# A change to a kernel

A Trainium2 kernel in Tile. Each change is traced through the code before it is run; then its result is given, and at the end why.

## The inputs

From the reference program:

~~~python
D_MODEL = 1024
BATCH = 1
SEQ = 512
DEPTH = 1
N_META = 16
EPS = 1e-6
DA_HEADS = 4
DA_HEAD_DIM = 64
DA_V_DIM = 2 * DA_HEAD_DIM
DA_WIDTH = DA_HEADS * DA_V_DIM
ROPE_THETA = 500000.0
ROPE_DIM = DA_HEAD_DIM // 4
Q_BLOCK = 128
GLA_HEADS = 4
GLA_DK = 64
GLA_DV = 128
GLA_WIDTH = GLA_HEADS * GLA_DV
GLA_GATE_RANK = 16
GLA_TAU = 16.0
GLA_CHUNK = 64
MIX_WIDTH = DA_WIDTH + GLA_WIDTH
IN_SIZES = (DA_HEADS * 2 * DA_HEAD_DIM, DA_HEADS * 2 * DA_HEAD_DIM, DA_WIDTH, GLA_HEADS * GLA_DK, GLA_HEADS * GLA_DK, GLA_WIDTH, GLA_WIDTH, GLA_GATE_RANK, GLA_GATE_RANK)
IN_WIDTH = sum(IN_SIZES)
PEER_HEADS = 8
PEER_NKEYS = 128
PEER_EXPERTS = PEER_NKEYS * PEER_NKEYS
PEER_KEY_DIM = 128
PEER_TOPK = 16
PEER_BLOCK = 256
kernel_name = 'hymba_diffattn_gla_peer_encoder'
_drawn_inputs = setup_inputs
def setup_inputs(seed: int = 0) -> dict:
    key = jax.random.key(seed)
    ks = jax.random.split(key, 24)
    nrm = lambda k, shape, s: jax.random.normal(k, shape, jnp.float32) * s
    gain = lambda k, shape: 1.0 + 0.02 * jax.random.normal(k, shape, jnp.float32)
    return {
        'x': nrm(ks[0], (BATCH, SEQ, D_MODEL), 1.0),
        'meta_tokens': nrm(ks[1], (N_META, D_MODEL), 1.0),
        'ln1_w': gain(ks[2], (DEPTH, D_MODEL)),
        'w_in': nrm(ks[3], (DEPTH, D_MODEL, IN_WIDTH), D_MODEL ** -0.5),
        'da_lambda_q1': nrm(ks[4], (DEPTH, DA_HEAD_DIM), 0.1),
        'da_lambda_k1': nrm(ks[5], (DEPTH, DA_HEAD_DIM), 0.1),
        'da_lambda_q2': nrm(ks[6], (DEPTH, DA_HEAD_DIM), 0.1),
        'da_lambda_k2': nrm(ks[7], (DEPTH, DA_HEAD_DIM), 0.1),
        'da_subln_w': gain(ks[8], (DEPTH, DA_V_DIM)),
        'gla_gate_w2_f': nrm(ks[9], (DEPTH, GLA_GATE_RANK, GLA_HEADS * GLA_DK), GLA_GATE_RANK ** -0.5),
        'gla_gate_b_f': nrm(ks[10], (DEPTH, GLA_HEADS * GLA_DK), 0.1),
        'gla_gate_w2_b': nrm(ks[11], (DEPTH, GLA_GATE_RANK, GLA_HEADS * GLA_DK), GLA_GATE_RANK ** -0.5),
        'gla_gate_b_b': nrm(ks[12], (DEPTH, GLA_HEADS * GLA_DK), 0.1),
        'gla_norm_w': gain(ks[13], (DEPTH, GLA_DV)),
        'w_out': nrm(ks[14], (DEPTH, MIX_WIDTH, D_MODEL), MIX_WIDTH ** -0.5),
        'ln2_w': gain(ks[15], (DEPTH, D_MODEL)),
        'peer_w_q': nrm(ks[16], (DEPTH, D_MODEL, PEER_HEADS * 2 * PEER_KEY_DIM), D_MODEL ** -0.5),
        'peer_sub_keys': nrm(ks[17], (DEPTH, PEER_HEADS, 2, PEER_NKEYS, PEER_KEY_DIM), PEER_KEY_DIM ** -0.5),
        'peer_u': nrm(ks[18], (DEPTH, PEER_EXPERTS, D_MODEL), D_MODEL ** -0.5),
        'peer_v': nrm(ks[19], (DEPTH, PEER_EXPERTS, D_MODEL), PEER_HEADS ** -0.5),
        'final_norm_w': gain(ks[20], (D_MODEL,)),
    }
def setup_inputs(seed=0):
    import zlib
    import numpy as np
    out = dict(_drawn_inputs(seed))
    spreads = {}
    factors = {'da_subln_w': 31.382,
     'gla_gate_b_f': 2.972,
     'gla_gate_b_b': 3.164,
     'gla_norm_w': 44.652,
     'final_norm_w': 25.839,
     'ln2_w': 18.465}
    for name, (base, spread) in spreads.items():
        noise = np.random.default_rng([zlib.crc32(name.encode()), seed]).standard_normal(out[name].shape)
        drawn = base * np.exp(spread * noise) if base else spread * noise
        out[name] = jnp.asarray(drawn.astype(out[name].dtype))
    for name, factor in factors.items():
        out[name] = (out[name] * factor).astype(out[name].dtype)
    return out
~~~

## The kernel

This version passes the check below. Parts that the changes do not touch are left out, as marked.

~~~python
import math
from contextlib import ExitStack
import numpy as np
import concourse.bass as bass
import concourse.tile as tile
from concourse import mybir
F32 = mybir.dt.float32
F32R = mybir.dt.float32r
F16 = mybir.dt.float16
BF = mybir.dt.bfloat16
I32 = mybir.dt.int32
I16 = mybir.dt.int16
U32 = mybir.dt.uint32
AF = mybir.ActivationFunctionType
ALU = mybir.AluOpType
AX = mybir.AxisListType
ORDER_DEP = mybir.DependencyInfo(mybir.DependencyClass.NoSync, mybir.DependencyReason.DATA)
SYNC = mybir.DependencyInfo(mybir.DependencyClass.Sync, mybir.DependencyReason.DATA)
PSUM = bass.MemoryType.PSUM
DRAM = bass.MemoryType.DRAM
P = 128
D = 1024
KD = D // P
T = 512
NT = T // P
NM = 16
TM = T + NM
EPS = 1e-6
H = 4
LAM0 = 0.2
PH = 8
NK = 128
TOPK = 16
NE = NK * NK
LEVELS = [64, 32, 16, 8, 4, 2, 1]
ND = T - P
GS = 2.0 ** 14
SB = 3
AHEAD = 2
LAG = 3
GP = 0
GS0 = 12
C1 = 3.0
WB = 4
WL = 1
SC = 16
TK = 1, 1, 1, 1
RB = 2
PT = {'gemm': 'g', 'half': 'g', 'meta': 'p', 'fin': 'p', 'gate': 'p', 'pair': 'a', 'kn': 'a', 'state': 'a', 'go': 'a', 'wo': 'g', 'hs': 'a', 'nat': 'a'}
TBUF = {'e': 3, 'g': 6, 'q': 4, 'x': 2}
TMAP = {'aT': 'g', 'dg': 'g', 'dy': 'g', 'ef': 'e', 'garr': 'g', 'go': 'q', 'gy': 'q', 'kn': 'g', 'lga': 'g', 'lgm': 'g', 'pr': 'e', 'qx': 'g', 'rdst': 'x', 'rraw': 'q', 'rsh': 'q', 'rss': 'q', 'sT': 'g', 'sil': 'x', 'sq': 'g', 'sql': 'g', 'w2': 'g', 'xT': 'e', 'xr': 'g', 'zT': 'g'}
GA = 4
NSTG = 2
ET = 4
RI = 100
VS = 4
VR = 5
VG = 6
RA = 0.4
RV = 0.85
RUV = 2.75
LA = 56
NCAND = 80
TCA = {'schedule_with_timeline_sim': True}
ORDER = 'GGGxGGGGGGGkGGggvgqggukugguqugguuukuvgqgukqgwuwuuuwwwuuuww'
ATAG = 'a'
BTAG = '-p'
BL = 32
OB = 8
QI = 2
DN = 3
VL = 2
DM = 4
PF = 3, 13, 2
PG = 33, 49, 1
PU = 100
def _emit(ctx, tc, I, out):
    nc = tc.nc
    cst = ctx.enter_context(tc.tile_pool(name="cst", bufs=1))
    stm = ctx.enter_context(tc.tile_pool(name="stm", bufs=3))
    big = ctx.enter_context(tc.tile_pool(name="big", bufs=1))
    drm = ctx.enter_context(tc.tile_pool(name="drm", bufs=1, space=DRAM))
    psum = {}
    def bank(shape=(P, 512), tag="a"):
        pool, bufs = psum[tag]
        return pool.tile(list(shape), F32, name="bank" + tag, tag="bank" + tag, bufs=bufs)
    def load_c(name, shape, dt=F32):
        t_ = cst.tile(list(shape), dt, name=name)
        nc.sync.dma_start(out=t_, in_=I[name])
        return t_
    def load_b(name, n):
        t_ = cst.tile([P, n], F32, name=name)
        nc.sync.dma_start(out=t_, in_=I[name].to_broadcast([P, n]))
        return t_
    def fetch(src):
        raw = stm.tile([P, 1024], F32, name="raw", tag="raw", bufs=RB)
        nc.sync.dma_start(out=raw, in_=src)
        return raw
    def stream(src, bufs=SB, eng=None, raw=None):
        raw = fetch(src) if raw is None else raw
        hi = stm.tile([P, 1024], F32R, name="hi", tag="hi", bufs=bufs)
        nc.scalar.copy(hi, raw)
        lo = stm.tile([P, 1024], F32R, name="lo", tag="lo", bufs=bufs)
        (eng or nc.vector).tensor_sub(lo, raw, hi.bitcast(F32))
        return hi, lo
    plan, ready = [], []
    def nxt():
        while plan and len(ready) < AHEAD + 1:
            ready.append(stream(*plan.pop(0)))
        return ready.pop(0)
    def mm3(o, ah, al, bh, bl, start, stop):
        nc.tensor.matmul(o, lhsT=ah, rhs=bh, start=start, stop=False)
        nc.tensor.matmul(o, lhsT=ah, rhs=bl, start=False, stop=False)
        return nc.tensor.matmul(o, lhsT=al, rhs=bh, start=False, stop=stop)
    last = [None]
    def split(hi, lo, src, eng=None):
        last[0] = nc.scalar.copy(hi, src).ins.name
        (eng or nc.vector).tensor_sub(lo, src, hi.bitcast(F32))
    def rstd(dst, ss, n):
        ln = nc.scalar.activation(dst, ss, AF.Ln, scale=1.0 / n, bias=eps[:dst.shape[0]])
        nc.scalar.activation(dst, dst, AF.Exp, scale=-0.5)
        nc.vector.tensor_scalar(ss, ss, 1.0 / n, EPS, op0=ALU.mult, op1=ALU.add)
        nc.vector.tensor_mul(ss, ss, dst)
        nc.vector.scalar_tensor_tensor(ss, ss, -0.5, dst, op0=ALU.mult, op1=ALU.mult)
        nc.vector.scalar_tensor_tensor(dst, ss, 1.5, dst, op0=ALU.add, op1=ALU.mult)
        return ln.ins
    nc.scalar.preload_act_table_set("natural_log_exp_and_others")
    ident = cst.tile([P, P], F32, name="ident")
    eps = cst.tile([P, 1], F32, name="eps")
    nc.vector.memset(eps, EPS)
    hn0 = cst.tile([P, D], F32, name="hn0")
    acc0 = cst.tile([P, D], F32, name="acc0")
    ln2 = cst.tile([P, KD], F32, name="ln2")
    hrs = cst.tile([P, NT], F32, name="hrs")
    hrow = cst.tile([P, T], F32, name="hrow")
    io16 = cst.tile([P, TOPK], F32, name="io16")
    def half(name, tag, j, n):
        return big.tile([P, KD // 2, n], F32R, name=f"{name}{j}", tag=f"{tag}{j}")
    def halves(name, tag, n):
        ts = [half(name, tag, j, n) for j in range(2)]
        return lambda k: ts[k // 4][:, k % 4, :]
    act_hi, act_lo = halves("act_hi", "hi", TM), halves("act_lo", "lo", TM)
    hT_d = drm.tile([P, KD, ND], F32, name="hT_d")
    W_d = drm.tile([P, ND // BL, NK, BL], F32, name="W_d")
    A_d = drm.tile([P, NK, ND], F32, name="A_d")
    front = ExitStack()
    psf = ctx.enter_context(tc.tile_pool(name="psf", bufs=1, space=PSUM))
    psum.update(a=(psf, 4), g=(psf, 2), p=(psf, 2))
    f1 = front.enter_context(tc.tile_pool(name="f1", bufs=1))
    f2 = front.enter_context(tc.tile_pool(name="f2", bufs=2))
    def tz(name, shape, dt=F32):
        tag = "t" + TMAP[name]
        return f2.tile(list(shape), dt, name=name, tag=tag, bufs=TBUF[TMAP[name]])
    def fx(name, shape, tag, dt=F32):
        return f1.tile(list(shape), dt, name=name, tag=tag)
    def top16(a, ai, sc):
        nc.vector.max(a[:, 0:8], sc)
        nc.vector.max_index(ai[:, 0:8], a[:, 0:8], sc)
        nc.vector.match_replace(sc, a[:, 0:8], sc, -3.0e38)
        nc.vector.max(a[:, 8:16], sc)
        nc.vector.max_index(ai[:, 8:16], a[:, 8:16], sc)
    def topk2(a, b, sm, cand, tf, eq, zs):
        ts_ = tsv[:, b, 2 * a:2 * a + 2].rearrange("p t h c r -> p (t h) c r")
        ti_ = tiv[:, b, 2 * a:2 * a + 2].rearrange("p t h c r -> p (t h) c r")
        nc.vector.tensor_copy(tf, ti_)
        nc.vector.tensor_add(cand[:, :, 0:16], ts_[:, :, 1, :], ts_[:, :, 0, 0:1].to_broadcast([P, PH, 16]))
        nc.vector.tensor_add(cand[:, :, 16:72].rearrange("p h (a b) -> p h a b", b=8),
                             ts_[:, :, 1, None, 0:8].to_broadcast([P, PH, 7, 8]),
                             ts_[:, :, 0, 1:8, None].to_broadcast([P, PH, 7, 8]))
        nc.vector.tensor_add(cand[:, :, 72:80], ts_[:, :, 0, 8:16], ts_[:, :, 1, 0:1].to_broadcast([P, PH, 8]))
        bsv = sm("bsv")
        bp = sm("bp", U32)
        for h in range(PH):
            top16(bsv[:, h, :], bp[:, h, :], cand[:, h, :])
            if h % 4 == 3:
                yield
        gate = sm("gate")
        nc.vector.tensor_sub(gate, bsv, bsv[:, :, 0:1].to_broadcast([P, PH, TOPK]))
        g4 = gate.rearrange("p (t h) r -> p t (h r)", h=4)
        nc.vector.tensor_mul(g4, g4, hrs[:, 2 * a:2 * a + 2, None].to_broadcast([P, 2, 4 * TOPK]))
        nc.scalar.activation(gate, gate, AF.Exp)
        nc.vector.tensor_reduce(zs, gate, axis=AX.X, op=ALU.add)
        nc.vector.reciprocal(zs, zs)
        def th(v):
            return v.rearrange("p (t h) r -> p t h r", h=4)
        def dst(j):
            return sel[:, j, 2 * a:2 * a + 2, 4 * b:4 * b + 4, :]
        nc.vector.tensor_mul(dst(0), th(gate), th(zs[:, :, None].to_broadcast([P, PH, TOPK])))
        row = sm("row", U32)
        nc.vector.tensor_scalar(row, bp, 3, None, op0=ALU.logical_shift_right)
        nc.vector.tensor_scalar(bp, bp, 7, None, op0=ALU.bitwise_and)
        rf = sm("rf")
        cf = sm("cf")
        nc.vector.tensor_copy(rf, row)
        nc.vector.tensor_copy(cf, bp)
        t9 = sm("t9")
        nc.vector.scalar_tensor_tensor(t9, rf, 9.0, cf, op0=ALU.is_equal, op1=ALU.mult)
        t1 = sm("bsv")
        nc.vector.tensor_scalar(t1, rf, 1.0, 8.0, op0=ALU.is_equal, op1=ALU.mult)
        nc.vector.tensor_add(cf, cf, t1)
        nc.vector.tensor_sub(cf, cf, t9)
        nc.vector.tensor_scalar(rf, rf, -1.0, 0.0, op0=ALU.add, op1=ALU.max)
        nc.vector.tensor_add(rf, rf, t9)
        yield
        for j, pos in enumerate((rf, cf)):
            nc.vector.tensor_tensor(eq, pos[:, :, :, None].to_broadcast([P, PH, TOPK, TOPK]),
                                    io16[:, None, None, :].to_broadcast([P, PH, TOPK, TOPK]), op=ALU.is_equal)
            nc.vector.tensor_mul(eq, eq, tf[:, :, j, None, :].to_broadcast([P, PH, TOPK, TOPK]))
            nc.vector.tensor_add(eq[:, :, :, :8], eq[:, :, :, :8], eq[:, :, :, 8:])
            nc.vector.tensor_add(eq[:, :, :, :4], eq[:, :, :, :4], eq[:, :, :, 4:8])
            nc.vector.tensor_add(eq[:, :, :, :2], eq[:, :, :, :2], eq[:, :, :, 2:4])
            nc.vector.tensor_add(dst(1 + j), th(eq[:, :, :, 0]), th(eq[:, :, :, 1]))
            yield
    anchors = []
    GB = 32
    def gather(src, hk):
        r = gat[0]()
        g = nc.gpsimd.indirect_dma_start(out=r, out_offset=None, in_=src,
                                         in_offset=bass.IndirectOffsetOnAxis(ap=idx[:, hk:hk + 1], axis=0))
        if len(anchors) > 2:
            tc.add_manual_dep(g.ins, anchors[-3], SYNC, reason="pace")
        return r
    pend = []
    lag = [LAG]
    def use():
        half, hk, r = pend.pop(0)
        if half:
            nc.vector.scalar_tensor_tensor(acc0, r, sact[:, hk:hk + 1], acc0, op0=ALU.mult, op1=ALU.add)
            return
        nc.vector.tensor_tensor_reduce(r, r, hn0, scale=1.0, scalar=0.0, op0=ALU.mult, op1=ALU.add,
                                       accum_out=sact[:, hk:hk + 1])
        if hk % GB == GB - 1:
            w = slice(hk + 1 - GB, hk + 1)
            nc.scalar.activation(sact[:, w], sact[:, w], AF.Gelu)
            nc.vector.tensor_mul(sact[:, w], sact[:, w], gate0.rearrange("p h r -> p (h r)")[:, w])
    def flush():
        while pend:
            use()
    def sparse():
        for half in range(2):
            for hk in range(NK):
                if len(pend) > lag[0]:
                    use()
                pend.append((half, hk, gather(I["uv"[half]], hk)))
                yield
        flush()
    plan += [(I["win_n"][c],) for c in (4, 5)] + [(I["win_z"],)] + [(I["win_t"][c],) for c in (8, 10)]
    cnt = dict.fromkeys("vkqgGxuw", 0)
    for step in ORDER + "w" * (KD - ORDER.count("w")):
        n = cnt[step]
        cnt[step] += 1
        if step == "v":
            plan += [(I["win_n"][c],) for c in (2 * n, 2 * n + 1)]
        elif step in "kq":
            plan += [(I["win_t"][n + 4 * "kq".index(step)],)]
        elif step == "x":
            plan += [(I["win_t"][c],) for c in (9, 11)]
        elif step == "G" and n == 7:
            plan += [(I["win_n"][c],) for c in (8, 9)]
# ... lines 260 to 264 left out
    plan += [(I["wq"][c],) for c in range(16)]
    plan[:] = [(p_[0], SB, nc.gpsimd if PF[0] <= i < PF[1] and i % PF[2] == 0 or PG[0] <= i < PG[1] and i % PG[2] == 0 else None) for i, p_ in enumerate(plan)]
    ln1 = f1.tile([P, KD], F32, name="ln1")
    xT = [tz("xT", [P, 2, TM]) for _ in range(KD // 2)]
# ... lines 269 to 281 left out
    rsn = f1.tile([P, NT + 1], F32, name="rsn")
    nrs = f1.tile([P, NT + 1], F32, name="nrs")
    rsb = hn0[:, :TM]
    ss = f1.tile([P, NT + 1], F32, name="ss")
# ... lines 286 to 293 left out
    am = f1.tile([P, KD, 2, NM], F32R, name="am")
# ... lines 295 to 297 left out
    for t in range(NT + 1):
        r = P if t < NT else 2 * NM
        xt = xin[t // 2][:, t % 2, :] if t < NT else xin[2]
        nc.scalar.activation(xt[:r], xt[:r], AF.Square, accum_out=ss[:r, t:t + 1])
    rstd(rsn, ss, D)
    nc.vector.tensor_scalar(nrs, rsn, -1.0, None, op0=ALU.mult)
    def row_scale():
# ... lines 305 to 307 left out
        dm = f2.tile([NM, NM], F32, name="dm")
# ... lines 309 to 317 left out
    nc.sync.dma_start(out=ln2, in_=I["ln2"])
    nc.sync.dma_start(out=io16, in_=I["iota"][:, :TOPK].to_broadcast([P, TOPK]))
    ropc = fx("ropc", [P, TM], "ropc")
    nc.sync.dma_start(out=ropc, in_=I["ropc"])
# ... lines 322 to 325 left out
    def gemm_t(meta):
        hi, lo = nxt()
        hi = hi.rearrange("p (k m) -> p k m", m=P)
        lo = lo.rearrange("p (k m) -> p k m", m=P)
        res = []
        for w in ((slice(0, TM // 2), slice(TM // 2, TM)) if meta else (slice(0, T),)):
            b = bank(tag=PT["gemm"])[:, :w.stop - w.start]
            for k in range(KD):
                mm3(b, hi[:, k, :], lo[:, k, :], act_hi(k)[:, w], act_lo(k)[:, w], k == 0, k == KD - 1)
            res.append((w, b))
        return res
    def proj_rope(c, meta):
        n = TM if meta else T
        raw = tz("rraw", [P, TM])
        dst = tz("rdst", [P, TM])
        for w, b in gemm_t(meta):
            nc.scalar.copy(raw[:, w], b)
        rr = rrs[c % 2]
        for d in range(0, P, 64):
            nc.sync.dma_start(out=rr[d:d + 8, :n], in_=raw[d + 8:d + 16, :n])
            nc.sync.dma_start(out=rr[d + 8:d + 16, :n], in_=raw[d:d + 8, :n])
        nc.vector.tensor_mul(dst[:, :n], rr[:, :n], rops[:, :n])
        nc.gpsimd.tensor_mul(raw[:, :n], raw[:, :n], ropc[:, :n])
        nc.vector.tensor_add(dst[:, :n], dst[:, :n], raw[:, :n])
        st_ = [f2.tile([P, T], F32R, name=f"st{'qk'[meta]}{j}") for j in range(2)]
        lo = f2.tile([P, T], F32R, name="stl") if meta else tz("sql", [P, T], F32R)
        for j in range(2):
            r, x = slice(64 * j, 64 * j + 64), slice(64 - 64 * j, 128 - 64 * j)
            nc.scalar.copy(st_[j][r], dst[r, :T])
            nc.gpsimd.tensor_sub(lo[r], dst[r, :T], st_[j][r].bitcast(F32))
            nc.sync.dma_start(out=st_[j][x].bitcast(F32), in_=(st_[j] if meta else lo)[r].bitcast(F32))
        return dst, st_, lo
    def proj_mm(b, t, k, hi, lo):
        if t < NT:
            cols = slice(t * P, t * P + P)
            mm3(b[:, :256], act_hi(k)[:, cols], act_lo(k)[:, cols], hi, lo, k == 0, k == KD - 1)
            return
        for j, w_ in enumerate((hi, lo)):
            nc.tensor.matmul(b[:2 * NM, :256], lhsT=am[:, k].rearrange("p j m -> p (j m)"), rhs=w_, start=(k + j == 0),
                             stop=(k + j == KD))
    def proj_half(c0, n, evac):
        parts = [nxt() for c in range(2)]
        for t in range(n):
            r = P if t < NT else 2 * NM
            b = bank(tag=PT["half"])
            for k in range(KD):
                hi, lo = parts[k // 4]
                w = slice((k % 4) * 256, (k % 4) * 256 + 256)
                proj_mm(b, t, k, hi[:, w], lo[:, w])
            evac(t, r, b[:r, :256])
    lam4 = fx("lam4", [P, 4, 64], "S0")
    nc.sync.dma_start(out=lam4.rearrange("p a b -> p (a b)"), in_=I["lam"].to_broadcast([P, 256]))
    lsum = f1.tile([P, 2], F32, name="lsum")
    ljunk = fx("ljunk", [P, 64], "S1")
    for j in range(2):
        nc.vector.tensor_tensor_reduce(ljunk, lam4[:, 2 * j, :], lam4[:, 2 * j + 1, :], scale=1.0, scalar=0.0,
                                       op0=ALU.mult, op1=ALU.add, accum_out=lsum[:, j:j + 1])
    nc.scalar.activation(lsum, lsum, AF.Exp)
    nlam = f1.tile([P, 1], F32, name="nlam")
    nc.vector.tensor_sub(nlam, lsum[:, 1:2], lsum[:, 0:1])
    nc.vector.tensor_scalar(nlam, nlam, -LAM0, None, op0=ALU.add)
    subw = acc0[:, D - 2 * NM * KD - P:D - 2 * NM * KD]
    nc.sync.dma_start(out=subw, in_=I["subln"].to_broadcast([P, P]))
    nc.vector.tensor_scalar(subw, subw, 1.0 - LAM0, None, op0=ALU.mult)
    glan = f1.tile([P, P], F32, name="glan")
    nc.sync.dma_start(out=glan, in_=I["glan"].to_broadcast([P, P]))
    mixa = fx("mixa", [P, 4, T], "mixa")
    mixb = fx("mixb", [P, 4, T], "mixb")
    smeta = f1.tile([P, H, NT, 2, NM], F32, name="smeta")
    mxm = f1.tile([P, H, NT, 2], F32, name="mxm")
    def proj_k(h):
        dst, ks, kl = proj_rope(h, True)
        kb = f2.tile([P, 2 * NM], F32, name="kb")
        nc.gpsimd.memset(kb, 0.0)
        for c in range(2):
            nc.gpsimd.tensor_copy(kb[64 * c:64 * c + 64, c * NM:c * NM + NM], dst[64 * c:64 * c + 64, T:])
        return ks, kl, kb
    def proj_q(h, kb):
        dst, qs_, _ = proj_rope(4 + h, False)
        b = bank(tag=PT["meta"])
        nc.tensor.matmul(b[:2 * NM], lhsT=kb, rhs=dst[:, :T], start=True, stop=True)
        sT = tz("sT", [2 * NM, T])
        nc.scalar.copy(sT, b[:2 * NM])
# ... lines 409 to 412 left out
        nc.scalar.copy(smeta[:, h], b)
        nc.vector.tensor_reduce(mxm[:, h], smeta[:, h], axis=AX.X, op=ALU.max)
        nc.vector.tensor_scalar(mxm[:, h], mxm[:, h], -0.125, None, op0=ALU.mult)
        return qs_
    def attn_unit(qt, h, da, tag="a", tot="-"):
# ... lines 418 to 425 left out
        mx = f2.tile([P, 2], F32, name="mx", bufs=4)
        for c in range(2):
            nc.vector.tensor_reduce(mx[:, c:c + 1], s[c], axis=AX.X, op=ALU.max)
        nb = f2.tile([P, 2], F32, name="nb", bufs=4)
        nc.vector.scalar_tensor_tensor(nb, mx, -0.125, mxm[:, h, qt], op0=ALU.mult, op1=ALU.min)
        pr = tz("pr", [P, 2, TM + NM])
        z = f2.tile([P, 4], F32, name="zz", bufs=4)
        for c in range(2):
            nc.scalar.activation(pr[:, c, :T], s[c], AF.Exp, bias=nb[:, c:c + 1], scale=0.125,
                                 accum_out=z[:, c:c + 1])
            nc.scalar.activation(pr[:, c, T:].rearrange("p (j m) -> p j m", j=2), sm[:, c, None, :].to_broadcast([P, 2, NM]), AF.Exp, bias=nb[:, c:c + 1], scale=0.125,
                                 accum_out=z[:, 2 + c:3 + c])
        zt = f2.tile([P, 2], F32, name="zt", bufs=4)
        nc.vector.scalar_tensor_tensor(zt, z[:, 2:4], 0.5, z[:, 0:2], op0=ALU.mult, op1=ALU.add)
        rz = f2.tile([P, 2], F32, name="rz", bufs=4)
        nc.vector.reciprocal(rz, zt)
        sf = f2.tile([P, 1], F32, name="sf", bufs=4)
        nc.vector.scalar_tensor_tensor(sf, zt[:, 0:1], nlam, rz[:, 1:2], op0=ALU.mult, op1=ALU.mult)
        nc.vector.scalar_tensor_tensor(pr[:, 0, :], pr[:, 1, :], sf, pr[:, 0, :], op0=ALU.mult, op1=ALU.add)
        bt, bo = s if tot == "-" else (bank(tag=tot), bank(tag=tot))
        bt = bt.rearrange("p (t n) -> p t n", n=P)
        btm, bo = bo[:, :P], bo[:, P:2 * P]
# ... lines 448 to 451 left out
        aTm = f2.tile([2 * NM, P], F32, name="aTm", bufs=2)
        nc.scalar.copy(aT, bt)
        nc.vector.tensor_copy(aTm, btm[:2 * NM, :P])
        for t in range(NT + 1):
            nc.tensor.matmul(bo, lhsT=aT[:, t, :] if t < NT else aTm, rhs=vN[t][:P if t < NT else 2 * NM, h * P:(h + 1) * P],
                             start=(t == 0), stop=(t == NT))
        nc.scalar.activation(da[:, qt, :], bo, AF.Copy, scale=rz[:, 0:1])
    def attn_fin(h, da):
        ss = f2.tile([P, NT], F32, name="ss4a")
        y = tz("dy", [P, NT, P])
        for t in range(NT):
            nc.vector.tensor_tensor_reduce(y[:, t, :], da[:, t, :], da[:, t, :], scale=1.0, scalar=0.0,
                                           op0=ALU.mult, op1=ALU.add, accum_out=ss[:, t:t + 1])
        rs = f2.tile([P, NT], F32, name="rs4a")
        rstd(rs, ss, P)
# ... lines 467 to 475 left out
    gb = f1.tile([P, 4], F32, name="gb")
# ... lines 477 to 479 left out
    ones = f1.tile([P, P + 1], F32, name="ones")
    nc.vector.memset(ones, 1.0)
    def proj_gv(pair):
        gv = fx(f"gv{pair}", [P, NT + 1, 256], "gvs")
        def ev(t, r, b):
            nc.scalar.activation(gv[:r, t, :], b, AF.Copy, scale=rsn[:r, t:t + 1])
# ... lines 486 to 495 left out
        for t in range(NT + 1):
            r = P if t < NT else 2 * NM
            ev(t, r, bs[t][:r, :256])
        return gv
# ... lines 500 to 510 left out
    def proj_g(c, meta, scale, name):
        o = f1.tile([P, TM if meta else T], F32, name=name)
        for w, b in gemm_t(meta):
            nc.vector.scalar_tensor_tensor(o[:, w], b, scale, rsb[:, w], op0=ALU.mult, op1=ALU.mult)
        return o
# ... lines 516 to 519 left out
    def proj_gr(pair):
        gr = fx(f"gr{pair}", [P, NT, 256], "grs")
        def ev(t, r, b):
            e = tz("sil", [P, 2, 256])
            nc.scalar.activation(e[:, 0], b, AF.Exp, scale=nrs[:, t:t + 1])
            nc.scalar.activation(e[:, 1], b, AF.Copy, scale=nrs[:, t:t + 1])
            y = gr[:, t, :]
            nc.scalar.activation(y, e[:, 0], AF.Ln, bias=1.0)
            nc.scalar.activation(y, y, AF.Exp, scale=-1.0)
            nc.vector.tensor_scalar(e[:, 0], e[:, 0], 1.0, 1.0e30, op0=ALU.add, op1=ALU.min)
            nc.vector.tensor_mul(e[:, 0], e[:, 0], y)
            nc.vector.scalar_tensor_tensor(e[:, 0], e[:, 0], -2.0, y, op0=ALU.add, op1=ALU.mult)
            nc.vector.tensor_mul(e[:, 1], e[:, 0], e[:, 1])
            nc.gpsimd.tensor_mul(gr[:, t, :].rearrange("p (h v) -> p h v", h=2),
                                 e[:, 1].rearrange("p (h v) -> p h v", h=2), glan[:, None, :].to_broadcast([P, 2, P]))
        proj_half(8 + 2 * pair, NT, ev)
        return gr
    def log_gate(dr, pair, n0, n1, garr):
        n = n1 - n0
        b = bank(tag=PT["gate"])
        nc.tensor.matmul(b[:, :n], lhsT=w2[:, dr * 256 + pair * P:dr * 256 + pair * P + P], rhs=zT[:, n0:n1],
                         start=True, stop=True)
        bias = gb[:, dr * 2 + pair:dr * 2 + pair + 1]
        a = tz("lga", [P, T])
        nc.scalar.activation(a[:, :n], b[:, :n], AF.Abs, bias=bias)
        nc.scalar.activation(a[:, :n], a[:, :n], AF.Exp, scale=-1.0)
        nc.scalar.activation(a[:, :n], a[:, :n], AF.Ln, bias=1.0)
        m = tz("lgm", [P, T])
        nc.vector.tensor_scalar(m[:, :n], b[:, :n], bias, 0.0, op0=ALU.add, op1=ALU.min)
        c = max(1, n // P)
        w = n // c
# ... lines 551 to 553 left out
    def gla_pair(pair):
        pre = []
        for dr in range(2):
            g = tz("garr", [P, 4, P + 1])
            log_gate(dr, pair, 0, T, g)
            pf = f1.tile([P, 4, P + 1], F32, name=f"pre{dr}")
            for c in range(4):
                nc.vector.tensor_tensor_scan(pf[:, c, :], ones, g[:, c, :], 0.0, op0=ALU.mult, op1=ALU.add)
            pre.append(pf)
        Fi, Bi = pre
        gm = f2.tile([P, 1, NM + 1], F32, name="gm")
        log_gate(0, pair, T, TM, gm)
        Fm = f2.tile([P, NM + 1], F32, name="Fm")
        nc.vector.tensor_tensor_scan(Fm, ones[:, :NM + 1], gm[:, 0, :], 0.0, op0=ALU.mult, op1=ALU.add)
        AT = [fx(f"AT{hh}", [P, 4, P], f"AT{hh}") for hh in range(2)]
        def pairmm(q_, k_, hh):
            rows = slice(64 * hh, 64 * hh + 64)
            b = bank((P, 4, P), tag=PT["pair"])
            for c in range(4):
                cs = slice(c * P, (c + 1) * P)
                nc.tensor.matmul(b[:, c, :], lhsT=k_[rows, cs], rhs=q_[rows, cs], start=True, stop=True)
            return b
# ... lines 576 to 578 left out
        for li, s in enumerate(LEVELS):
            ef = tz("ef", [P, 2, T])
            nb = P // (2 * s)
            E = ef[:, 0, :].rearrange("p (c b w s) -> p c b w s", c=4, b=nb, w=2)
# ... lines 583 to 585 left out
            sh = [P, 4, nb, s]
            fm = vf[:, :, :, 0, s - 1:s].to_broadcast(sh)
            bm_ = vb[:, :, :, 1, 0:1].to_broadcast(sh)
            nc.vector.tensor_sub(E[:, :, :, 1, :], vf[:, :, :, 1, :], fm)
            nc.vector.tensor_sub(E[:, :, :, 0, :], bm_, vb[:, :, :, 0, :])
            nc.gpsimd.tensor_sub(Fv[:, :, :, 0, :], fm, vf[:, :, :, 0, :])
            nc.gpsimd.tensor_sub(Fv[:, :, :, 1, :], vb[:, :, :, 1, :], bm_)
            nc.scalar.activation(ef, ef, AF.Exp, scale=1.0 / 16.0)
            nc.vector.tensor_mul(ef[:, 0, :], ef[:, 0, :], gq[pair])
            nc.vector.tensor_mul(ef[:, 1, :], ef[:, 1, :], gk[pair][:, :T])
            for hh in range(2):
                b = pairmm(ef[:, 0, :], ef[:, 1, :], hh)
                nc.vector.copy_predicated(AT[hh], msk[:, li, None, :].to_broadcast([P, 4, P]), b)
            yield
        gv = proj_gv(pair) if pair else gv0
        gr = proj_gr(pair)
        yield
        qx, st = [], []
        for dr in range(2):
            A = pre[dr]
            ef = tz("ef", [P, 2, T])
            E = ef[:, 0, :].rearrange("p (c w) -> p c w", c=4)
            Fv = ef[:, 1, :].rearrange("p (c w) -> p c w", c=4)
            tot = A[:, :, P:].to_broadcast([P, 4, P])
            if dr == 0:
                nc.scalar.activation(E, A[:, :, 1:], AF.Exp, scale=1.0 / 16.0)
                nc.vector.tensor_sub(Fv, tot, A[:, :, 1:])
                nc.scalar.activation(Fv, Fv, AF.Exp, scale=1.0 / 16.0)
            else:
                nc.scalar.activation(Fv, A[:, :, :P], AF.Exp, scale=1.0 / 16.0)
                nc.vector.tensor_sub(E, tot, A[:, :, :P])
                nc.scalar.activation(E, E, AF.Exp, scale=1.0 / 16.0)
            dt = f2.tile([P, 4], F32, name="dtot")
            nc.scalar.activation(dt, A[:, :, P], AF.Exp, scale=1.0 / 16.0)
            q_ = tz("qx", [P, T])
            nc.vector.tensor_mul(q_, ef[:, 0, :], gq[pair])
# ... lines 622 to 628 left out
            S = fx(f"S{dr}", [P, 4, P], f"S{dr}")
            if dr == 0:
                em = f2.tile([P, 2, NM], F32, name="em")
                mb = [P, 2, NM]
                nc.vector.tensor_sub(em, Fm[:, None, NM:].to_broadcast(mb), Fm[:, None, 1:].to_broadcast(mb))
                nc.scalar.activation(em, em, AF.Exp, scale=1.0 / 16.0)
                nc.vector.tensor_mul(em, em, gk[pair][:, None, T:].to_broadcast(mb))
                bm2 = bank(tag=PT["state"])
                nc.tensor.transpose(out=bm2[:2 * NM, :P], in_=em.rearrange("p j m -> p (j m)"), identity=ident)
                kmn = f2.tile([2 * NM, P], F32, name="kmn")
# ... lines 639 to 644 left out
                order = [(0, 1), (1, 2), (2, 3)]
            else:
                order = [(3, 2), (2, 1), (1, 0)]
            for n_, (c, c1) in enumerate(order):
                b = bank(tag=PT["state"])
                nc.tensor.matmul(b[:, :256], lhsT=kn[:, c, :], rhs=gv[:, c, :], start=True, stop=True)
                for hh in range(2):
                    r = slice(64 * hh, 64 * hh + 64)
                    if dr == 1 and n_ == 0:
                        nc.vector.tensor_copy(S[r, c1, :], b[r, hh * P:hh * P + P])
                    else:
                        nc.vector.scalar_tensor_tensor(S[r, c1, :], S[r, c, :], dt[r, c:c + 1],
                                                       b[r, hh * P:hh * P + P], op0=ALU.mult, op1=ALU.add)
            st.append(S)
            yield
        for hh in range(2):
            h = pair * 2 + hh
# ... lines 662 to 673 left out
            ss = f2.tile([P, 4], F32, name="ss4")
            for c in range(4):
                nc.vector.tensor_tensor_reduce(y[:, c, :], go[:, c, :], go[:, c, :], scale=1.0, scalar=0.0,
                                               op0=ALU.mult, op1=ALU.add, accum_out=ss[:, c:c + 1])
            rs = f2.tile([P, 4], F32, name="rs4")
            rstd(rs, ss, P)
# ... lines 680 to 685 left out
            nc.scalar.copy(mixb[:, h, :], b.rearrange("p c n -> p (c n)"))
            yield
    vN = [f1.tile([P, 512], F32, name=f"vN{t}") for t in range(NT + 1)]
    def proj_v(hf):
        def evv(t, r, b):
            nc.scalar.activation(vN[t][:r, hf * 256:hf * 256 + 256], b, AF.Copy, scale=rsn[:r, t:t + 1])
        proj_half(2 * hf, NT + 1, evv)
# ... lines 693 to 695 left out
    def wo_pass(c, ks):
        if c % 2 == 0:
            wos[:] = nxt()
        b = bank(tag=PT["wo"])
        for j in range(4):
            w = slice(((c % 2) * 4 + j) * P, ((c % 2) * 4 + j + 1) * P)
            k = ks + j
            mm3(b, wos[0][:, w], wos[1][:, w], mix_hi[0](k), mix_lo[0](k), j == 0, j == 3)
        return b
    def wo_first(c):
        if c == 0:
            mix_hi.append(halves("mix_hi", "hi", T))
            mix_lo.append(halves("mix_lo", "lo", T))
            for k in range(4):
                split(mix_hi[0](4 + k), mix_lo[0](4 + k), mixb[:, k, :])
        xr = tz("xr", [P, T])
        nc.sync.dma_start(out=xr, in_=I["xT"][:, c, :T])
        b = wo_pass(c, 4)
        hc = fx(f"hT{c}", [P, T], ptag[c])
        nc.vector.tensor_add(hc, xr, b)
        hT.append(hc)
    qkv, kps, da = [], [], None
    cnt = dict.fromkeys("vkqgGxuw", 0)
    for step in ORDER:
# ... lines 720 to 737 left out
        else:
            if n % NT == 0:
                da = f2.tile([P, NT, P], F32, name="da")
# ... lines 741 to 748 left out
    def hg_split(c):
        j = c // 4
        if c % 4 == 0:
            hg[j] = [half(n, n[-2:], 1 - j, T) for n in ("hg_hi", "hg_lo")]
        hi, lo = (x[:, c % 4, :] for x in hg[j])
        nc.scalar.activation(hi, hT[c], AF.Copy, scale=ln2[:, c:c + 1])
        nc.vector.scalar_tensor_tensor(lo, hT[c], ln2[:, c:c + 1], hi.bitcast(F32), op0=ALU.mult, op1=ALU.subtract)
    def wo_post(c, b):
        hc = hT[c]
        nc.vector.tensor_add(hc, hc, b)
        if c < 4:
            hg_split(c)
        nc.sync.dma_start(out=hT_d[:, c, :], in_=hc[:, P:])
        sq = tz("sq", [P, T])
        nc.scalar.activation(sq, hc, AF.Square)
        if c == 0:
            sqs.append(sq)
        else:
            nc.gpsimd.tensor_add(sqs[0], sqs[0], sq)
    prev = None
# ... lines 769 to 774 left out
    for c in range(4, KD):
        hg_split(c)
    nc.sync.dma_start(out=hn0, in_=I["ln2r"].to_broadcast([P, D]))
    for hf in range(2):
        b = bank((P, 4, P), tag=PT["nat"])
# ... lines 780 to 785 left out
    hss = f1.tile([P, NT], F32, name="hss")
# ... lines 787 to 795 left out
    def hn_hi(k):
        return hg[k // 4][0][:, k % 4, :]
    def hn_lo(k):
        return hg[k // 4][1][:, k % 4, :]
    front.close()
    w1 = ctx.enter_context(tc.tile_pool(name="w1", bufs=1))
    sel = w1.tile([P, 3, NT, PH, TOPK], F32, name="sel")
    gate0 = sel[:, 0, 0]
    idx = w1.tile([P, NK], I32, name="idx")
    sact = w1.tile([P, NK], F32, name="sact")
    w2p = ctx.enter_context(tc.tile_pool(name="w2p", bufs=2))
    mid = ExitStack()
    tk1 = mid.enter_context(tc.tile_pool(name="tk1", bufs=1))
    tk2 = mid.enter_context(tc.tile_pool(name="tk2", bufs=2))
    qst = ExitStack()
    qs = qst.enter_context(tc.tile_pool(name="qs", bufs=1))
    keys = qs.tile([P, 2 * PH, NK], F32, name="keys")
    nc.sync.dma_start(out=keys, in_=I["keys"])
    tsv = tk1.tile([P, 2, NT, 4, 2, TOPK], F32, name="tsv")
    tiv = tk1.tile([P, 2, NT, 4, 2, TOPK], U32, name="tiv")
    gat = [lambda: tk1.tile([P, D], F32, name="gat", tag="gat", bufs=GA)]
    def topk2w(a, b):
        def sm(name, dt=F32):
            return tk2.tile([P, PH, TOPK], dt, name="sm_" + name)
        return topk2(a, b, sm, tk2.tile([P, PH, NCAND], F32, name="cand"), tk2.tile([P, PH, 2, TOPK], BF, name="tf"),
                     tk1.tile([P, PH, TOPK, TOPK], BF, name="eq", tag="gat", bufs=GA), tk2.tile([P, PH], F32, name="zs"))
    un_hi = w1.tile([P, KD, ND], F32R, name="un_hi")
    un_lo = w1.tile([P, KD, ND], F32R, name="un_lo")
    for k in range(KD):
        hk = qs.tile([P, ND], F32, name="hk", bufs=2)
# ... lines 826 to 829 left out
    for hp in range(2 * PH):
# ... lines 831 to 837 left out
        pq = qs.tile([P, T], F32, name="pq", bufs=2)
# ... lines 839 to 842 left out
        sc = qs.tile([P, NT, NK], F32, name="sc", bufs=SC)
# ... lines 844 to 854 left out
    wk = mid.enter_context(tc.tile_pool(name="wk", bufs=1))
    wk2 = mid.enter_context(tc.tile_pool(name="wk2", bufs=2))
    ioh = wk.tile([P, NK, QI], F16, name="ioh")
    iof = wk.tile([P, NK], F32, name="iof")
    nc.sync.dma_start(out=iof, in_=I["iota"].to_broadcast([P, NK]))
    nc.vector.tensor_copy(ioh, iof[:, :, None].to_broadcast([P, NK, QI]))
    sp = sparse()
    def residual(c2):
        hr = vp.tile([P, 2, ND], F32, name="hr", tag="vraw", bufs=VR)
        nc.sync.dma_start(out=hr, in_=hT_d[:, 2 * c2:2 * c2 + 2, :])
        for cc in range(2):
            c = 2 * c2 + cc
            for t in range(NT - 1):
                nc.tensor.matmul(vacc[t][c // 4][:, (c % 4) * P:(c % 4 + 1) * P], lhsT=hr[:, cc, t * P:(t + 1) * P],
                                 rhs=ident, start=False, stop=False, skip_group_check=True)
    def wbuild():
        for tk in tks:
            for _ in tk:
                yield 3.0
        nc.vector.scalar_tensor_tensor(idx, sel[:, 1, 0].rearrange("p h r -> p (h r)"), float(NK),
                                       sel[:, 2, 0].rearrange("p h r -> p (h r)"), op0=ALU.mult, op1=ALU.add)
        yield C1
        cur = {}
        def prep(t, m0):
            if m0 == 0:
# ... lines 880 to 882 left out
                gT = wk2.tile([P, P], F32, name="gT")
                nc.scalar.activation(gT, tr[:, 0, :], AF.Copy, scale=GS)
                iT = wk2.tile([P, 2, P], F16, name="iT")
                nc.scalar.copy(iT, tr[:, 1:3, :])
                gh = wk2.tile([P, P], F16, name="gh")
                nc.vector.tensor_copy(gh, gT)
                gl = wk2.tile([P, P], F16, name="gl")
# ... lines 890 to 893 left out
            def tok(v):
                return v[:, m0:m0 + OB].rearrange("p (g q) -> p g q", q=QI)[:, :, None, :].to_broadcast(sh)
            oh = big.tile([P, 4] + sh[1:], F16, name="oh", tag=("hi0", "hi1", "lo0", "lo1")[(t * P + m0) // OB % WB])
            o12, ol, od = oh[:, :2], oh[:, 2], oh[:, 3]
            for j in range(2):
                nc.vector.tensor_tensor(o12[:, j], tok(iT[:, j]), ioh[:, None, :, :].to_broadcast(sh), op=ALU.is_equal)
            nc.vector.tensor_mul(ol, o12[:, 0], tok(gl))
            if m0 // OB % DM < DN:
                nc.vector.tensor_mul(od, o12[:, 0], tok(gh))
            else:
                for m in range(OB):
                    nc.scalar.activation(od[:, m // QI, :, m % QI], o12[:, 0, m // QI, :, m % QI], AF.Copy,
                                         scale=gT[:, m0 + m:m0 + m + 1])
            return o12, ol, od
        steps = [(t, m0) for t in range(1, NT) for m0 in range(0, P, OB)]
        prs = []
        for n, (t, m0) in enumerate(steps):
            if (t, m0) == (1, P - OB * (WL + 1)):
                for ab in late:
                    for _ in topk2w(*ab):
                        yield 4.0
            while len(prs) <= WL and n + len(prs) < len(steps):
                prs.append(prep(*steps[n + len(prs)]))
            o12, ol, od = prs.pop(0)
            q0 = m0 % BL
            if q0 == 0:
                stg = wk.tile([P, NK, BL], F32, name="stg", bufs=NSTG)
            for g_ in range(OB // 4):
                b = bank((P, 4, NK))
                for q2 in range(4):
                    m_ = divmod(4 * g_ + q2, QI)
                    w_ = o12[:, 1, m_[0], :, m_[1]]
                    nc.tensor.matmul(b[:, q2, :], lhsT=w_, rhs=od[:, m_[0], :, m_[1]], start=True, stop=False)
                    nc.tensor.matmul(b[:, q2, :], lhsT=w_, rhs=ol[:, m_[0], :, m_[1]], start=False, stop=True)
                qq = q0 + 4 * g_
                nc.scalar.activation(stg[:, :, qq:qq + 4].rearrange("p i n -> p n i"), b, AF.Copy, scale=1.0 / GS)
            if q0 + OB == BL:
                nc.sync.dma_start(out=W_d[:, ((t - 1) * P + m0) // BL], in_=stg)
            yield 2.2
    U, V = {}, {}
    gelus = []
    def u_split(i):
        if i < NK and i not in U:
            U[i] = stream(I["uT"][i], eng=nc.gpsimd if i < LA and i % PU != PU - 1 else None)
    def v_split(i):
        if i < NK and i not in V:
            raw = vp.tile([P, 1024], F32, name="vraw", tag="vraw", bufs=VR)
            nc.sync.dma_start(out=raw, in_=I["v"][i * P:(i + 1) * P, :])
            vhl = big.tile([P, 2, 1024], F32R, name="vhl", tag=("hi0", "hi1", "lo0")[i % 3])
            V[i] = vhl[:, 0, :], vhl[:, 1, :]
            split(V[i][0], V[i][1], raw)
    def u_tile(i, spill):
        u_split(i)
        uh, ul = U.pop(i)
        uh = uh.rearrange("p (k m) -> p k m", m=P)
        ul = ul.rearrange("p (k m) -> p k m", m=P)
        b = bank(tag="g")
        for k in range(KD):
            m = mm3(b[:, :ND], uh[:, k, :], ul[:, k, :], un_hi[:, k, :], un_lo[:, k, :], k == 0, k == KD - 1)
        if spill:
            anchors.append(m.ins.name)
        act = w1.tile([P, ND], F32, name="act", bufs=3)
        gelus.append(nc.scalar.activation(act, b[:, :ND], AF.Gelu).ins.name)
        if spill:
            nc.scalar.dma_start(out=A_d[:, i, :], in_=act)
        return act
    WI = 4
    vacc, tail = [], []
    def v_tile(i, act, wt):
        gs_ = w2p.tile([P, ND], F32, name="gs_", tag="p2k", bufs=4)
        nc.vector.tensor_mul(gs_.rearrange("p (b n) -> p b n", n=BL), act.rearrange("p (b n) -> p b n", n=BL), wt)
        gh_ = w2p.tile([P, ND], F32R, name="gh_", bufs=max(2, VL))
        gl_ = w2p.tile([P, ND], F32R, name="gl_", bufs=max(2, VL))
        v_split(i)
        split(gh_, gl_, gs_)
        tail.append((i, gh_, gl_) + V.pop(i))
        if NK - VL <= i < NK - 1:
            return
        m = None
        for t in range(NT - 1):
            tc_ = slice(t * P, (t + 1) * P)
            for j, gh_, gl_, vh, vl in tail:
                for dh in range(2):
                    dc = slice(dh * 512, dh * 512 + 512)
                    o = vacc[t][dh]
                    m0 = nc.tensor.matmul(o, lhsT=gh_[:, tc_], rhs=vh[:, dc], start=(j == 0), stop=False, skip_group_check=True)
                    if m and i == NK - 1:
                        tc.add_manual_dep(m0.ins, m.ins.name, ORDER_DEP, reason="order")
                    nc.tensor.matmul(o, lhsT=gh_[:, tc_], rhs=vl[:, dc], start=False, stop=False, skip_group_check=True)
                    m = nc.tensor.matmul(o, lhsT=gl_[:, tc_], rhs=vh[:, dc], start=False, stop=(j == NK - 1), skip_group_check=True)
        tail.clear()
        anchors.append(m.ins.name)
    credit = [0.0]
    def pull(n):
        credit[0] += n
        while credit[0] >= 1.0:
            credit[0] -= 1.0
            next(sp, None)
    def v_init():
        flush()
        mid.close()
        vp_ = ctx.enter_context(tc.tile_pool(name="vp", bufs=1))
        gat[0] = lambda: vp_.tile([P, D], F32, name="gat", tag="gat", bufs=VG)
        lag[0] = VG - 1
        vacc.extend([bank(tag="aap"[t]) for _ in range(2)] for t in range(NT - 1))
        return vp_
    WA = {}
    def w_load(b):
        if b * WI < NK and b not in WA:
            wa = vp.tile([P, 2, WI, ND], F32, name="wa", bufs=3)
            wt = wa[:, 0].rearrange("p w n -> p (w n)").rearrange("p (b w n) -> p b w n", w=WI, n=BL)
            nc.sync.dma_start(out=wt, in_=W_d[:, :, b * WI:b * WI + WI, :])
            if b * WI < LA:
                nc.sync.dma_start(out=wa[:, 1], in_=A_d[:, b * WI:b * WI + WI, :])
            WA[b] = wt, wa[:, 1]
# ... lines 1009 to 1012 left out
    u_split(1)
    for i in range(LA):
        u_tile(i, True)
        u_split(i + 2)
        while done < total * (i + 1) / (LA - ET - 1):
            c = next(wb, None)
            if c is None:
                break
            done += c
        if i == LA - ET:
            for _ in wb:
                pass
# ... lines 1025 to 1027 left out
            w_load(0)
        if GS0 <= i < LA - ET - GP:
            pull(RA)
    acts = {}
    for i in range(NK):
        if i % WI == 0:
            w_load(i // WI)
            w_load(i // WI + 1)
        if i >= LA - 3:
            u_split(i + 3)
        if LA - 1 <= i < NK - 1:
            acts[i + 1] = u_tile(i + 1, False)
        wt, sa = WA[i // WI]
        v_tile(i, acts.pop(i) if i >= LA else sa[:, i % WI, :], wt[:, :, i % WI, :])
        v_split(i + 2)
        if RI <= i < RI + KD // 2:
            residual(i - RI)
        if i >= VS:
            pull(RV if i < LA else RUV)
    for _ in sp:
        pass
    fnw = vp.tile([P, D], F32, name="fnw", tag="gat", bufs=VG)
    nc.sync.dma_start(out=fnw, in_=I["fnw"].to_broadcast([P, D]))
    def finish(t, src):
        o = vp.tile([P, D], F32, name="fo", tag="gat", bufs=VG)
        jk = vp.tile([P, D], F32, name="fj", tag="vraw", bufs=VR)
        ss = w2p.tile([P, 2], F32, name="fss", bufs=NT)
# ... lines 1055 to 1059 left out
        rs = w2p.tile([P, 1], F32, name="frs", bufs=NT)
        nc.vector.tensor_add(ss[:, 0:1], ss[:, 0:1], ss[:, 1:2])
        tc.add_manual_dep(rstd(rs, ss[:, 0:1], D), pre.ins.name, ORDER_DEP, reason="table")
# ... lines 1063 to 1068 left out
    tc.add_manual_dep(pre.ins, last[0], SYNC, reason="table")
# ... lines 1070 to 1076 left out
    def tcols(c0, n=P):
        return w[:, c0:c0 + n].reshape(KD, P, n).transpose(1, 0, 2)
# ... lines 1079 to 1138 left out
def kernel(**inputs):
    import concourse.bacc as bacc
    from concourse.bass_utils import run_bass_kernel_spmd
    arrays = _lay(inputs)
    nc = bacc.Bacc("TRN2", target_bir_lowering=False, num_devices=1)
    I = {k: nc.dram_tensor(k, v.shape, mybir.dt.from_np(v.dtype), kind="ExternalInput").ap() for k, v in arrays.items()}
    out = nc.dram_tensor("out", (T, D), F32, kind="ExternalOutput").ap()
    with tile.TileContext(nc, **TCA) as tc, ExitStack() as ctx:
        _emit(ctx, tc, I, out)
    r = run_bass_kernel_spmd(nc, [arrays], core_ids=[0])
    return r.results[0]["out"].reshape(1, T, D)
~~~

## The check

Each version is built for the chip and then run in the instruction-level simulator with its race detector on. The run must end, and the outputs must be finite and agree with the reference within bounds. A version can fail by a data race, a semaphore race, a deadlock, NaN or inf, wrong values, a read of memory that it has not written, or a refusal by the build. The simulator fills memory that was never written with NaN and refuses most reads of bytes that still belong to an earlier tile. Tile gives a tile its slot at its first write; tiles of one tag take their slots in the order in which the code first writes them, while other ready work may be reordered; a deadlock over slots is found when the kernel is built.

## Change 1, to the kernel above

~~~diff
--- before.py
+++ after.py
@@ -51,7 +51,7 @@
 TMAP = {'aT': 'g', 'dg': 'g', 'dy': 'g', 'ef': 'e', 'garr': 'g', 'go': 'q', 'gy': 'q', 'kn': 'g', 'lga': 'g', 'lgm': 'g', 'pr': 'e', 'qx': 'g', 'rdst': 'x', 'rraw': 'q', 'rsh': 'q', 'rss': 'q', 'sT': 'g', 'sil': 'x', 'sq': 'g', 'sql': 'g', 'w2': 'g', 'xT': 'e', 'xr': 'g', 'zT': 'g'}
 GA = 4
 NSTG = 2
-ET = 4
+ET = 6
 RI = 100
 VS = 4
 VR = 5
@@ -59,7 +59,7 @@
 RA = 0.4
 RV = 0.85
 RUV = 2.75
-LA = 56
+LA = 58
 NCAND = 80
 TCA = {'schedule_with_timeline_sim': True}
 ORDER = 'GGGxGGGGGGGkGGggvgqggukugguqugguuukuvgqgukqgwuwuuuwwwuuuww'
@@ -178,14 +178,10 @@
         nc.vector.tensor_sub(gate, bsv, bsv[:, :, 0:1].to_broadcast([P, PH, TOPK]))
         g4 = gate.rearrange("p (t h) r -> p t (h r)", h=4)
         nc.vector.tensor_mul(g4, g4, hrs[:, 2 * a:2 * a + 2, None].to_broadcast([P, 2, 4 * TOPK]))
-        nc.scalar.activation(gate, gate, AF.Exp)
-        nc.vector.tensor_reduce(zs, gate, axis=AX.X, op=ALU.add)
-        nc.vector.reciprocal(zs, zs)
         def th(v):
             return v.rearrange("p (t h) r -> p t h r", h=4)
         def dst(j):
             return sel[:, j, 2 * a:2 * a + 2, 4 * b:4 * b + 4, :]
-        nc.vector.tensor_mul(dst(0), th(gate), th(zs[:, :, None].to_broadcast([P, PH, TOPK])))
         row = sm("row", U32)
         nc.vector.tensor_scalar(row, bp, 3, None, op0=ALU.logical_shift_right)
         nc.vector.tensor_scalar(bp, bp, 7, None, op0=ALU.bitwise_and)
@@ -210,7 +206,13 @@
             nc.vector.tensor_add(eq[:, :, :, :4], eq[:, :, :, :4], eq[:, :, :, 4:8])
             nc.vector.tensor_add(eq[:, :, :, :2], eq[:, :, :, :2], eq[:, :, :, 2:4])
             nc.vector.tensor_add(dst(1 + j), th(eq[:, :, :, 0]), th(eq[:, :, :, 1]))
-            yield
+            if j == 0:
+                yield
+        nc.scalar.activation(gate, gate, AF.Exp)
+        nc.vector.tensor_reduce(zs, gate, axis=AX.X, op=ALU.add)
+        nc.vector.reciprocal(zs, zs)
+        nc.vector.tensor_mul(dst(0), th(gate), th(zs[:, :, None].to_broadcast([P, PH, TOPK])))
+        yield
     anchors = []
     GB = 32
     def gather(src, hk):
@@ -947,7 +949,7 @@
         uh, ul = U.pop(i)
         uh = uh.rearrange("p (k m) -> p k m", m=P)
         ul = ul.rearrange("p (k m) -> p k m", m=P)
-        b = bank(tag="g")
+        b = bank(tag="ggp"[i % 3] if i < LA - ET else "g")
         for k in range(KD):
             m = mm3(b[:, :ND], uh[:, k, :], ul[:, k, :], un_hi[:, k, :], un_lo[:, k, :], k == 0, k == KD - 1)
         if spill:
~~~

### Trace

1. Hunks in order. `ET` 4→6 and `LA` 56→58 alter the spill loop, the Gpsimd split choice, the `A_d` load condition and the pull rates. In `topk2`, the Exp, reduce, reciprocal and `dst(0)` product move behind the `j` loop, with a yield between the two trips and one after the product; tiles `gate`, `zs`, `sel` (tag `sm_gate`, 2 buffers). In `u_tile` the PSUM tag becomes `"ggp"[i % 3]` while `i < LA - ET`, else `"g"`.

2. `topk2`: does any consumer now read `sel[:, 0]` early? Yields before: two from `h % 4 == 3`, one after `rf`, two in the loop, five. Now: two, one, one and one, five. `wbuild` exhausts every `tk` before `idx` is built, and `late` generators run fully inside their `for`. `dst(0)` is written before the last yield. Lines 845–853, which build `tks`, are left out.

3. Does the longer life of `gate` or `zs` block a slot? Between its first write and the Exp, the only `sm` requests are `row`, `rf`, `cf`, `t9` and a second `bsv`. No tile of `sm_gate` is requested again within one call, so two slots suffice. `cand`, `eq` and `tf` are unaffected. The Exp reads values already scaled by `hrs`; the arithmetic is unchanged.

4. `late` against `prep`: at step n=(1,112) the held list contains n only, so `prep(1,120)` and all t=2 preps come after it. The moved product is therefore still written before its transposes.

5. PSUM: `psum.update(a=(psf, 4), g=(psf, 2), p=(psf, 2))` is 8 banks, unchanged. Trips: i=0 g, 1 g, 2 p, ..., 50 p, 51 g; i=52 = 58−6 takes g by the else. Does p collide with `vacc.extend([bank(tag="aap"[t]) ...)`, which holds both p slots to the end? The last p user is i=50, freed by its Gelu. `vacc` tiles are first written in `v_tile`, after the spill loop in code order, and no later `u_tile` asks for p. If `prep`'s left-out lines also use p, `wb` is drained at `i == LA - ET`. Output `b[:, :ND]` is 384 fp32, inside one 2 KiB bank, and every slot opens with `start` at k=0. As the Trainium skill's PSUM page states, that clears the written-bits of the bank, so a stale accumulation from another user cannot leak in.

6. The drain point: old 56−4=52, new 58−6=52. The pacing divisor stays 51, and `GS0 <= i < 52` stays. Five trips, 53..57, now follow it instead of three.

7. Streams: the last spill trip i=57 runs `u_split(59)`. In the v loop, i=55 and 56 find 58 and 59 present; i=57 splits 60, then `u_tile(58)` pops. Live entries are 58, 59, 60 in three `hi`/`lo` slots. That fits exactly, as the old 56, 57, 58 did.

8. Gather pacing: 40×0.4 + 54×0.85 + 70×2.75 = 16 + 45.9 + 192.5 = 254.4 of 256; `for _ in sp` runs the rest. `fnw` comes after it.

9. `A_d`: writer is `nc.scalar.dma_start(out=A_d[:, i, :], in_=act)` under `spill`, for i=0..57. Reader is `if b * WI < LA:` then `A_d[:, b * WI:b * WI + WI, :]`, WI=4. First b=0 reads 0..3; middle b=7 reads 28..31; b=13 reads 52..55, all written. With the old 56 that was the last one. Now b=14: 56 < 58 holds, and the DMA reads rows 56..59. Rows 58 and 59 come from `u_tile(i + 1, False)`, which does not spill. Does another printed line write `A_d[:, 58]`? The tile is declared once in `drm` and only `u_tile` writes it.

10. Are those values consumed? `acts.pop(i) if i >= LA else sa[...]` takes 58 and 59 from `acts`, so outputs would not carry the NaN. But the load itself, issued by `w_load(14)` at i=52 of the v loop, reads 2×384×4 = 3072 bytes per partition of DRAM that nothing ever wrote. The check names such a read as a failure in its own right, whatever becomes of the value.

11. Weighing: the top-k move, the p banks and the stream slots close. The read of `A_d` rows 58 and 59 happens on every schedule, since 58 is not a multiple of 4. The forecast is an unwritten-memory read at block 14. The remaining doubt is whether a copy whose NaN is never used is flagged; values alone would come out right.

Verdict before the run: it reads memory that it has not written, or goes out of bounds (chance of passing: 21 in 100).

### Result

The version produced NaN or inf.

~~~text
NonfiniteError: A_d_82 has 98304 nan elements, 50%
~~~

## Trying a fix

Steps 9 and 10 found it: the 98304 NaN elements of `A_d` are 128×2×384, and 50% is half of block 14's four rows. `LA = 58` set it off; the load in `w_load` has to stop at row `LA`, keeping the new split.

~~~diff
--- before.py
+++ after.py
@@ -1007,5 +1007,6 @@
             nc.sync.dma_start(out=wt, in_=W_d[:, :, b * WI:b * WI + WI, :])
             if b * WI < LA:
-                nc.sync.dma_start(out=wa[:, 1], in_=A_d[:, b * WI:b * WI + WI, :])
+                na = min(WI, LA - b * WI)
+                nc.sync.dma_start(out=wa[:, 1, :na, :], in_=A_d[:, b * WI:b * WI + na, :])
             WA[b] = wt, wa[:, 1]
     wb = wbuild()
~~~

For b=14 `na` is 2, so the load reads rows 56 and 57, both spilled; blocks 0 to 13 still load four. The unfilled quarter-slots of `wa` are never read, because `v_tile` takes 58 and 59 from `acts`. The slot count and space do not change. The build had already got past slots and deadlock. What remains is a fault later in the v loop, such as a race around the shared p banks, which the stop could have hidden. Chance of passing: 88 in 100.

The patched version passed the check.

The run confirms that the load cut at `LA` passes, though the patched version was not run on a chip. The patch cures the fault: block 14 no longer reads the two unstored rows, and no wait is added. It keeps `LA = 58` and the rest of the change. The top-k move and the `"ggp"` banks passed together, so neither is proven alone.

## Why change 1 failed

The rule comes from the code: a guard that tests only a block's first row is safe if `LA` is a multiple of `WI` or the load is cut at `LA`. The original `LA = 56`, 14 blocks, protected these lines.

On a chip the stale rows would be loaded but never used: `acts.pop(i) if i >= LA else sa[...]` takes 58 and 59 from `acts`. By the code only the checker objects; not run on a chip.

The trace in hindsight. The cause was reached; the run reported as NaN found in `A_d` what step 11 forecast as an "unwritten-memory read". Step 9 decided it: "the DMA reads rows 56..59"; step 10 rightly placed the load at i = 52. Recounted: step 8's gather sum, step 6's drain at 52 and step 2's five yields before and after hold. The first result settles step 11's doubt: a copy of unused NaN is flagged. Step 3 speaks of a longer life of `gate` or `zs`, but only `gate` lives longer: the first write of `zs`, its reduce, moved together with its last use. Step 2 left lines 845–853 unseen, and step 5 hedged on `prep`; the patched version keeps the moved product and the `"ggp"` banks and passes with both.

To carry over. When a change moves a spill limit such as `LA`, recount the reader's blocks: under this check, a guard that tests only a block's first row needs the limit to be a multiple of the block size, a load cut at the limit, or the extra rows written before the load, even if the extra rows are never used.
